# A change to a kernel

A Trainium2 kernel in Tile for eight cores. Each change is traced through the code before it is run; then its result is given, and at the end why.

## The inputs

From the reference program:

~~~python
D_MODEL = 1024
BATCH = 1
SEQ = 256
DEPTH = 2
N_HEADS = 8
HEAD_DIM = 128
N_KV_HEADS = 2
Q_PER_KV = N_HEADS // N_KV_HEADS
ATTN_WIDTH = N_HEADS * HEAD_DIM
KV_WIDTH = N_KV_HEADS * HEAD_DIM
IDX_HEADS = 8
IDX_DIM = 64
TOPK_MAX = 256
Q_BLOCK = 128
ROPE_THETA = 500000.0
ROPE_FRACTION = 4
SSD_EXPAND = 2
SSD_INNER = SSD_EXPAND * D_MODEL
SSD_HEAD_DIM = 64
SSD_HEADS = SSD_INNER // SSD_HEAD_DIM
SSD_GROUPS = 4
SSD_HEADS_PER_GROUP = SSD_HEADS // SSD_GROUPS
SSD_STATE = 128
SSD_CONV = 4
SSD_CHUNK = 128
SSD_CONV_DIM = SSD_INNER + 2 * SSD_GROUPS * SSD_STATE
FFN_DIM = 2816
FFN_CONV = 3
NORM_EPS = 1e-6
IN_SPLITS = (ATTN_WIDTH, KV_WIDTH, KV_WIDTH, IDX_HEADS * IDX_DIM, IDX_DIM, IDX_HEADS,
             SSD_INNER, SSD_CONV_DIM, SSD_HEADS, D_MODEL, D_MODEL)
IN_COLS = (ATTN_WIDTH + 2 * KV_WIDTH + IDX_HEADS * IDX_DIM + IDX_DIM + IDX_HEADS
           + SSD_INNER + SSD_CONV_DIM + SSD_HEADS + 2 * D_MODEL)
kernel_name = 'hybrid_dsa_ssd_convffn'
~~~

The reference program's inputs, by name, type and shape, before any split over the cores:

~~~text
x: bfloat16 [1, 256, 1024]
norm_mix_w: bfloat16 [2, 1024]
w_in: bfloat16 [2, 1024, 9320]
ssd_conv_w: bfloat16 [2, 4, 3072]
ssd_conv_b: bfloat16 [2, 3072]
ssd_dt_bias: bfloat16 [2, 32]
ssd_a_log: bfloat16 [2, 32]
ssd_d: bfloat16 [2, 32]
ssd_norm_w: bfloat16 [2, 2048]
w_proj_attn: bfloat16 [2, 1024, 1024]
w_proj_ssd: bfloat16 [2, 2048, 1024]
w_out: bfloat16 [2, 1024, 1024]
norm_ffn_w: bfloat16 [2, 1024]
ffn_w_up: bfloat16 [2, 1024, 5632]
ffn_conv_w: bfloat16 [2, 3, 5632]
ffn_conv_b: bfloat16 [2, 5632]
ffn_w_down: bfloat16 [2, 2816, 1024]
norm_final_w: bfloat16 [1024]
~~~

## The kernel

This version passes the check below. Parts that the changes do not touch are left out, as marked.

~~~python
import numpy as np
import ml_dtypes
import concourse.bass as bass
from concourse import mybir
A = mybir.ActivationFunctionType
O = mybir.AluOpType
X = mybir.AxisListType.X
BF = mybir.dt.bfloat16
F32 = mybir.dt.float32
ALL8 = ("core_a", "core_b", "hbm")
GROUPS = [list(range(8))]
EPS = 1e-6
SCALE = 128 ** -0.5
NEG = -1.0e30
def input_shard_spec():
    return {
        "ssd_dt_bias": (None, ALL8),
        "ssd_a_log": (None, ALL8),
        "ssd_d": (None, ALL8),
        "ssd_norm_w": (None, ALL8),
        "w_proj_attn": (None, None, ALL8),
        "w_proj_ssd": (None, ALL8, None),
# ... lines 23 to 27 left out
def _rope(rot, reps, width, seq):
    half = rot // 2
    inv = 500000.0 ** (-np.arange(0, rot, 2, dtype=np.float32) / rot)
    ang = np.arange(seq, dtype=np.float32)[None, :] * inv[:, None]
    c1, s1 = np.cos(ang), np.sin(ang)
    cos = np.ones((width, seq), np.float32)
# ... lines 34 to 40 left out
    return np.tile(cos, (reps, 1)), np.tile(sin, (reps, 1)), np.kron(np.eye(reps, dtype=np.float32), perm)
def _consts():
    bf = ml_dtypes.bfloat16
    P = 128
    i = np.arange(P)
    ident = np.eye(P, dtype=np.float32)
    tri1 = (i[:, None] <= i[None, :]).astype(np.float32)
    neg = np.where(tri1 > 0, 0.0, -30000.0)
    negi = NEG * ident
    ca, sa, pa = _rope(32, 1, 128, 256)
    ci, si, pi = _rope(16, 2, 64, 256)
    sel32 = (i[:, None] % 32 == np.arange(32)[None, :]).astype(np.float32)
    ones = np.ones((P, P), np.float32)
    mj = (i[:, None] // 32 == np.arange(4)[None, :]).astype(np.float32)
    mj8 = np.concatenate([mj, mj], 1)
    trio = np.concatenate([tri1, np.ones((P, P), np.float32)], 1)
    cb = np.concatenate([ident, pi, sel32, mj8, negi, trio, neg, pa[:, :32], ones], 1)
    cf = np.concatenate([ci, si], 1)[:16]
    c32 = np.concatenate([ca, sa], 1)[:32]
    t = np.arange(256)
    cm = np.where(t[None, :] <= t[:, None], 0.0, 1.0).astype(np.float32)
    own = np.stack([np.concatenate([16 * c + np.arange(16), 128 + 16 * c + np.arange(16)]) for c in range(8)])
    cmo = cm[own.reshape(-1)]
    tab = np.concatenate([np.concatenate([ci[:, o], si[:, o]], 1) for o in own], 1)
    f32 = np.float32
    return cb.astype(bf), cf.astype(f32), c32.astype(f32), cmo.astype(bf), tab.astype(f32)
def kernel(tc, ins, outs):
    nc = tc.nc
    V, S, T, G = nc.vector, nc.scalar, nc.tensor, nc.gpsimd
    out = outs[0]
    cb_np, cf_np, c32_np, cm_np, tab_np = _consts()
    cb_d = nc.inline_tensor(cb_np, name="cbf")
    cf_d = nc.inline_tensor(cf_np, name="cff")
    c32_d = nc.inline_tensor(c32_np, name="c32")
    cm_d = nc.inline_tensor(cm_np, name="cmk")
    tab_d = nc.inline_tensor(tab_np, name="ctab")
    pid = nc.sync.partition_id()
    pidv = nc.vector.partition_id()
    pidg = nc.gpsimd.partition_id()
    pgv = pidv // 2
    w_in = ins["w_in"]
    E = mybir.EngineType
    import contextlib
    es = contextlib.ExitStack()
    with es:
        cp = es.enter_context(tc.sbuf_pool(name="consts", bufs=1))
        wp = es.enter_context(tc.sbuf_pool(name="weights", bufs=1))
        ap_ = es.enter_context(tc.sbuf_pool(name="acts", bufs=1))
        pp = es.enter_context(tc.psum_pool(name="psum", bufs=1))
        es.enter_context(tc.manual_schedule(engines={E.PE, E.DVE, E.Activation, E.Pool, E.SP}))
        def ps(shape, dt=F32, name="ps"):
            return pp.tile(shape, dt, name=name, tag="ps", bufs=8)
        def sb(shape, dt, name, bufs=1, tag=None):
            return ap_.tile(shape, dt, name=name, tag=tag or name, bufs=bufs)
        def dma(o, i):
            return nc.sync.dma_start(out=o, in_=i)
        fz = cp.tile([128, 256], BF, name="fz")
        V.memset(fz[:], 0.0)
        def fill(n):
            p = ps([128, 256], F32, "pfill")
            for _ in range(n):
                T.matmul(p[:], fz[:, 0:128], fz[:], start=True, stop=True)
        prowN = cp.tile([8, 128], BF, name="prowN")
        prowB = cp.tile([14, 128], BF, name="prowB")
        prowA = cp.tile([12, 256], BF, name="prowA")
        prowF = cp.tile([16, 352], BF, name="prowF")
# ... lines 107 to 109 left out
        NI = 128 + 128 + 32 + 8 + 128
        cbi = cp.tile([128, NI], BF, name="cbi")
        cbr = cp.tile([128, cb_np.shape[1] - NI], BF, name="cbr")
        S.dma_start(out=cbi[:], in_=cb_d[:, 0:NI])
        dma(prowN[:, :], ins["norm_mix_w"][0, :].rearrange("(k c) -> k c", c=128))
        for b in range(2):
            dma(x_tok[:, b, :], ins["x"][0, 128 * b:128 * b + 128, :])
        S.preload_act_table_set("natural_log_exp_and_others")
        cf = cp.tile([128, 2, 256], F32, name="cf")
        G.memset(cf[:, 0, :], 1.0)
        G.memset(cf[:, 1, :], 0.0)
        for hh in range(2):
            G.dma_start(out=cf[64 * hh:64 * hh + 16].rearrange("p a b -> p (a b)"), in_=cf_d[:, :])
        cosq = cp.tile([128, 2, 32], F32, name="cosq")
        G.dma_start(out=cosq[:].rearrange("p a b -> p (a b)"), in_=tab_d[:, bass.ds(pidg * 64, 64)])
        inv = cp.tile([32, 256], BF, name="inv")
        G.dma_start(out=inv[:], in_=cm_d[bass.ds(pidg * 32, 32), :])
        G.dma_start(out=prowB[10:12, :], in_=ins["norm_mix_w"][:, bass.ds(pidg * 128, 128)])
        G.dma_start(out=prowB[12:14, :], in_=ins["norm_ffn_w"][:, :])
        G.dma_start(out=prowA[10:12, :], in_=ins["ssd_norm_w"][:, :])
        dsm = cp.tile([128, 3, 2, 4], BF, name="dsm")
        for k, nm in enumerate(("ssd_dt_bias", "ssd_a_log", "ssd_d")):
            G.dma_start(out=dsm[:, k], in_=ins[nm][:, :].unsqueeze(0).broadcast_to([128, 2, 4]))
        Wt = [{}, {}]
        def after(inst, gate):
            tc.add_manual_dep(inst.ins, gate.ins.name, mybir.DependencyInfo(mybir.DependencyClass.Sync, mybir.DependencyReason.DATA), reason="load paced")
        def wload(l, key, gate=None):
            W = Wt[l]
            p = pid
            def d(o, i):
                inst = nc.sync.dma_start(out=o, in_=i)
                if gate is not None:
                    after(inst, gate)
            def wl(key, cols, off):
                t = wp.tile([128, 8, cols], BF, name=f"{key}{l}", tag=key)
                W[key] = t
                d(t[:, :, :], w_in[l, :, off].rearrange("(k p) n -> p k n", p=128))
            kv = p // 4
            if key == "kiw":
                wl("kiw", 72, slice(2048, 2120))
            elif key == "iq":
                wl("iq", 512, slice(1536, 2048))
            elif key == "xs":
                wl("xs", 256, bass.ds(p * 256 + 4168, 256))
            elif key == "bc":
                wl("bc", 128, bass.ds((p % 2) * 512 + (p // 2) * 128 + 6216, 128))
            elif key == "vdt":
                t = wp.tile([128, 8, 132], BF, name=f"vdt{l}", tag="vdt")
                W["vdt"] = t
                d(t[:, :, 128:132], w_in[l, :, bass.ds(p * 4 + 7240, 4)].rearrange("(k p) n -> p k n", p=128))
                d(t[:, :, 0:128], w_in[l, :, bass.ds(kv * 128 + 1280, 128)].rearrange("(k p) n -> p k n", p=128))
            elif key == "q":
                wl("q", 128, bass.ds(p * 128, 128))
            elif key == "k":
                wl("k", 128, bass.ds(kv * 128 + 1024, 128))
            elif key == "z":
                wl("z", 256, bass.ds(p * 256 + 2120, 256))
            elif key == "ga":
                wl("ga", 128, bass.ds(p * 128 + 7272, 128))
            elif key == "gs":
                wl("gs", 128, bass.ds(p * 128 + 8296, 128))
            elif key == "pa":
                W["pa"] = wp.tile([128, 8, 128], BF, name=f"wpa{l}", tag="wpa")
                d(W["pa"][:], ins["w_proj_attn"][l, :, :].rearrange("(k p) n -> p k n", p=128))
            elif key == "ps":
                W["ps"] = wp.tile([128, 2, 1024], BF, name=f"wps{l}", tag="wps")
                d(W["ps"][:], ins["w_proj_ssd"][l, :, :].rearrange("(k p) n -> p k n", p=128))
            elif key == "wo":
                W["wo"] = wp.tile([128, 8, 128], BF, name=f"wo{l}", tag="wo")
                d(W["wo"][:], ins["w_out"][l, :, :].rearrange("(k p) n -> p k n", p=128))
            elif key in ("up0", "up1"):
                q = int(key[2])
                if q == 0:
                    W["up"] = wp.tile([128, 8, 704], BF, name=f"up{l}")
                d(W["up"][:, :, 352 * q:352 * q + 352], ins["ffn_w_up"][l, :, bass.ds(p * 352 + 2816 * q, 352)].rearrange("(k p) n -> p k n", p=128))
            elif key in ("dn0", "dn1", "dn2"):
                t_ = int(key[2])
                if t_ == 0:
                    W["dn"] = wp.tile([128, 3, 8, 128], BF, name=f"dn{l}")
                m = 128 if t_ < 2 else 96
                d(W["dn"][0:m, t_], ins["ffn_w_down"][l, :, :].rearrange("(r x) n -> x r n", r=8)[128 * t_:128 * t_ + m])
        wload(0, "kiw")
        wload(0, "iq")
        dma(cbr[:], cb_d[:, NI:])
        bco = (pid % 2) * 512 + (pid // 2) * 128
        dma(prowB[0:8, :], cw[:, :, bass.ds(bco + 2048, 128)].rearrange("l j c -> (l j) c"))
        dma(prowB[8:10, :], cbias[:, bass.ds(bco + 2048, 128)])
        dma(prowA[0:8, :], cw[:, :, bass.ds(pid * 256, 256)].rearrange("l j c -> (l j) c"))
        dma(prowA[8:10, :], cbias[:, bass.ds(pid * 256, 256)])
        cs32 = cp.tile([32, 2, 256], F32, name="cs32")
        dma(cs32[:].rearrange("p a b -> p (a b)"), c32_d[:, :])
        for key in ("vdt", "bc", "k", "q", "xs", "z", "ps", "ga", "gs", "pa"):
            wload(0, key)
        xo_tok = cp.tile([128, 2, 128], BF, name="xo_tok")
        offs = {}
        for t_, lst in ((cbi, (("id", 128), ("pi", 128), ("sel", 32), ("mj", 8), ("negi", 128))), (cbr, (("trio", 256), ("neg", 128), ("pa", 32), ("ones", 128)))):
            o = 0
            for nm, n in lst:
                offs[nm] = t_[:, o:o + n]
                o += n
        idb, trio, negm, negi, pa, pi, sel, ones_b, mj8 = (offs[k] for k in ("id", "trio", "neg", "negi", "pa", "pi", "sel", "ones", "mj"))
        ci, si = cf[:, 0, :], cf[:, 1, :]
        ones_f = cp.tile([128, 128], F32, name="ones_f")
        V.memset(ones_f[:], 1.0)
        hneg8 = cp.tile([128, 2, 4], F32, name="hneg8")
        V.memset(hneg8[:], -0.5)
        hneg = hneg8[:, 0, 0:2]
        U = [cp.tile([128, 259], BF, name=f"u{i}") for i in range(3)]
        FU = {(q, t_): cp.tile([128 if t_ < 2 else 96, 258], BF, name=f"fu{q}{t_}") for q in range(2) for t_ in range(3)}
# ... lines 219 to 222 left out
        qibd = cp.tile([128, 4, 64], BF, name="qibd")
        V.memset(qibd[:], 0.0)
        idf = cp.tile([128, 128], F32, name="idf")
        V.tensor_copy(idf[:], idb)
        xh = sb([128, 8, 256], BF, "xh", 2)
        pnm = ps([128, 32], BF, "ptp")
        ss0 = sb([128, 2], F32, "ss0")
        fill(18)
        T.transpose(pnm[:, 0:8], prowN[:, :], idb[0:8, 0:8])
        pcN = cp.tile([128, 8], F32, name="pcN")
        V.tensor_copy(pcN[:], pnm[:, 0:8])
        pcB = cp.tile([128, 14], F32, name="pcB")
        for k in range(8):
# ... lines 236 to 238 left out
            if k in (1, 3, 5):
                S.activation(xh[:, k, :], p[:], A.Copy, scale=pcN[:, k:k + 1])
            else:
                V.tensor_scalar(xh[:, k, :], p[:], pcN[:, k:k + 1], None, O.mult)
        junk = sb([128, 8, 256], BF, "junk", 1, "pBd")[:].rearrange("p (b c) t -> p b (c t)", b=2)
        for b in range(2):
            S.activation(junk[:, b], x_tok[:, b, :], A.Square, accum_out=ss0[:, b:b + 1])
        fill(5)
        nfin = cp.tile([128, 128], BF, name="nfin")
        ca, sa = cs32[:, 0, :], cs32[:, 1, :]
        pcA = cp.tile([128, 2, 12], F32, name="pcA")
        pcF = cp.tile([128, 3, 16], F32, name="pcF")
        dgs = [{}, {}]
        dsf = cp.tile([128, 3, 2, 4], F32, name="dsf")
        negA = cp.tile([128, 2, 4], F32, name="negA")
        nhalf = cp.tile([128, 2], F32, name="nhalf")
        def params1():
            p = ps([128, 14], BF, "ptpb")
            T.transpose(p[:], prowB[:, :], idb[0:14, 0:14])
            V.tensor_copy(pcB[:], p[:])
            p = ps([128, 2, 12], BF, "ptpa")
            for a in range(2):
                T.transpose(p[:, a, :], prowA[:, 128 * a:128 * a + 128], idb[0:12, 0:12])
            V.tensor_copy(pcA[:], p[:])
        def params1b():
            V.tensor_scalar(nhalf[:], pcB[:, 12:14], 0.5, None, O.mult)
        def params2():
            p = ps([128, 3, 16], BF, "ptpf")
            for a in range(3):
                n = 128 if a < 2 else 96
                T.transpose(p[0:n, a, :], prowF[:, 128 * a:128 * a + n], idb[0:16, 0:16])
            V.tensor_copy(pcF[:, 0:2, :], p[:, 0:2, :])
            V.tensor_copy(pcF[0:96, 2, :], p[0:96, 2, :])
        def conv_col(l, t_, j):
            return pcA[:, t_, 4 * l + j:4 * l + j + 1] if t_ < 2 else pcB[:, 4 * l + j:4 * l + j + 1]
        def snw_col(l, pr):
            return pcA[:, pr, 10 + l:11 + l]
        def f_col(l, q, t_, j):
            r = (3 * l + j) * 2 + q
            n = 128 if t_ < 2 else 96
            return pcF[0:n, t_, r:r + 1]
        def f_bias(l, q, t_):
            r = 12 + 2 * l + q
            n = 128 if t_ < 2 else 96
            return pcF[0:n, t_, r:r + 1]
        def diag(eng, o_, i_, col):
            if eng is S:
                S.activation(o_, i_, A.Copy, scale=col)
            else:
                eng.tensor_scalar(o_, i_, col, None, O.mult)
        def conv_diags(l, eng, tiles):
            D = dgs[l]
            if "cd" not in D:
                D["cd"] = cp.tile([128, 12, 128], BF, name=f"cd{l}")
            for t_ in tiles:
                for j in range(4):
                    D["c", t_, j] = D["cd"][:, 4 * t_ + j, :]
                    diag(eng, D["c", t_, j], idb, conv_col(l, t_, j))
        def d_diags(l, eng):
            D = dgs[l]
            dd = cp.tile([128, 2, 128], BF, name=f"dd{l}")
            for pr in range(2):
                D["d", pr] = dd[:, pr, :]
                for hh in range(2):
                    r0 = 64 * hh
                    h = 2 * pr + hh
                    diag(eng, dd[r0:r0 + 64, pr, :], idb[r0:r0 + 64, :], dsf[r0:r0 + 64, 2, l, h:h + 1])
        FDIAG = [(0, 0), (0, 1), (0, 2), (1, 1), (1, 2)]
        def ffn_diags(l, eng, which=FDIAG):
            D = dgs[l]
            if "fd" not in D:
                D["fd"] = cp.tile([128, 18, 128], BF, name=f"fd{l}")
# ... lines 311 to 321 left out
        def rstd_act(v, shape, name):
            lnv = sb(shape, F32, name + "_l", 2)
            S.activation(lnv[:], v, A.Ln)
            r = sb(shape, F32, name + "_r", 2)
            last_act[0] = S.activation(r[:], lnv[:], A.Exp, scale=-0.5)
            return r
        def rstd_pow(v, name):
            r = sb([128, 2], F32, name + "_r", 2)
            G.tensor_tensor(r[:], v, hneg, O.pow)
            return r
        def bcast_d(r, name):
            d = sb([128, 2, 128], F32, name + "_d", 2)
            for b in range(2):
                V.tensor_scalar(d[:, b, :], idf[:], r[:, b:b + 1], None, O.mult)
            return d
        def bcast_p(d, name):
            p = ps([128, 256], F32, name + "_p")
            for b in range(2):
                T.matmul(p[:, 128 * b:128 * b + 128], ones_f[:], d[:, b, :], start=True, stop=True)
            f = sb([128, 256], F32, name + "_f", 2)
            S.copy(f[:], p[:])
            return f
        class Exchange:
            def __init__(self, stream, outs, n):
                self.cm = tc.collective(replica_groups=GROUPS, shared_outs=outs, sems=n, stream=stream)
                self.cc = self.cm.__enter__()
                self.sems = list(self.cc.sems)
            def send(self, dsts, srcs, pat):
                sem = self.sems.pop(0)
                n = sum(self.cc.remote_dma_broadcast_einops(d, s, remote_sem=sem, **pat) for d, s in zip(dsts, srcs))
                self.cc.wait_inc(sem, n, acquire=list(dsts))
            def close(self):
                self.cm.__exit__(None, None, None)
        AGP = dict(repeat="R p f -> S p R f")
        A2A = dict(rearrange="R p (S a) f -> S p (R a) f")
        wki2 = [None]
        def make_wki2(l):
            wki2[0] = sb([128, 8, 2, 64], BF, "wki2")
            V.tensor_copy(wki2[0][:], Wt[l]["kiw"][:, :, 0:64].unsqueeze(2).broadcast_to([128, 8, 2, 64]))
        last_red = [None]
        def ss_sum(s8, name):
            tot = sb([128, 2], F32, name + "_sst", 2)
            last_red[0] = V.tensor_reduce(out=tot[:], in_=s8[:].rearrange("p r b -> p b r"), axis=X, op=O.add)
            return tot[:]
        def sum_a2a(dst, dg=None):
            p = ps([128, 256], F32, "a2s")
            for b in range(2):
                for r in range(8):
                    rhs = idb if dg is None else dg[:, b, r // 2, :]
                    T.matmul(p[:, 128 * b:128 * b + 128], dst[:, r, 128 * b:128 * b + 128], rhs, start=r == 0, stop=r == 7)
            return p
        def proj_evac(p, src, b, hf):
            sv = src[:].rearrange("p s (b d) -> p s b d", b=2)
            pv = p[:].rearrange("p (s d) -> p s d", s=4)
            o_ = sv[:, 4 * hf:4 * hf + 4, b, :]
            if hf == 0:
                V.tensor_copy(o_, pv)
            else:
                S.copy(o_, pv)
        def new_src(name):
            return sb([128, 8, 256], BF, name + "_src", 1, "a2src")
        for l in range(2):
            W, D = Wt[l], dgs[l]
            def lin(w, n=128, c0=0, name="lin", src=None, hook=None):
                p = ps([n, 256], F32, name)
                src = xh if src is None else src
                for k in range(8):
                    if hook is not None and k == 4:
                        hook()
                    T.matmul(p[:], w[:, k, c0:c0 + n], src[:, k, :], start=k == 0, stop=k == 7)
                return p
            bcall = sb([128, 8, 256], BF, "bcall", 1, "a2dst")
            msk0 = sb([128, 128], BF, "msk0")
            msk1 = sb([128, 256], BF, "msk1")
            aall = sb([128, 8, 256], BF, "aall", 1, "mall")
            y8 = sb([128, 8, 2], F32, "y_ss8")
            bdst = sb([128, 8, 256], BF, "pB_dst", 1, "pBd")
            mall = sb([128, 8, 256], BF, "mall", 1, "mallb")
            ex = Exchange("m", [bcall[:], msk0[:], msk1[:], aall[:], y8[:], bdst[:], mall[:]], 6)
            if l == 0:
                make_wki2(0)
            xq = sb([128, 8, 2, 16], BF, "xq")
            V.tensor_copy(xq[:].rearrange("p k b t -> p (k b) t"),
                          xh[:].rearrange("p k (b t) -> p (k b) t", b=2)[:, :, bass.ds(pidv * 16, 16)])
            xqf = xq[:].rearrange("p k b t -> p k (b t)")
            xq4 = sb([128, 8, 4, 32], BF, "xq4")
            V.tensor_copy(xq4[:], xqf.unsqueeze(2).broadcast_to([128, 8, 4, 32]))
            if l == 0:
                v0 = sb([128, 2], F32, "v0")
                V.tensor_scalar(v0[:], ss0[:], 1.0 / 1024, EPS, O.mult, O.add)
                vsum = v0[:]
            else:
                vsum = ss_sum(s8x, "m")
                for key in ("q", "bc", "xs", "z", "ps", "ga"):
                    wload(1, key, last_red[0])
            rs = rstd_act(vsum, [128, 2], "rx")
            rd = sb([128, 2, 128], F32, "rsx_d", 2)
            for b in range(2):
                S.activation(rd[:, b, :], idf[:], A.Copy, scale=rs[:, b:b + 1])
            pki = lin(wki2[0][:].rearrange("p k a c -> p k (a c)"), name="pki")
            kir = sb([128, 256], BF, "kir")
# ... lines 423 to 431 left out
            def k_swap():
                p = ps([128, 256], F32, "psw")
                T.matmul(p[:], pi, kir[:], start=True, stop=True)
                if l == 1:
                    return p
                V.tensor_tensor(t2[:], p[:], si, O.mult)
            if l == 0:
# ... lines 439 to 445 left out
            wic = sb([128, 2], F32, "wic")
            V.tensor_reduce(out=wic[:], in_=wim[:], axis=X, op=O.add)
            wsel = sb([128, 2, 32], BF, "wsel")
            for g in range(2):
                V.tensor_scalar(wsel[:, g, :], sel, wic[:, g:g + 1], None, O.mult)
            qir = sb([128, 4, 32], BF, "qir")
            S.copy(qir[:], pq[:])
            if l == 1:
                psw = k_swap()
            rsb = bcast_p(rd, "rsx")
            pqs = ps([128, 4, 32], F32, "pqs")
            T.matmul(pqs[:].rearrange("p a b -> p (a b)"), pi, qir[:].rearrange("p a b -> p (a b)"), start=True, stop=True)
            q1 = sb([128, 4, 32], F32, "q1")
            cq = cosq[:, 0, :].unsqueeze(1).broadcast_to([128, 4, 32])
# ... lines 460 to 463 left out
            ki = sb([128, 256], BF, "ki")
            G.tensor_tensor(ki[:], t1[:], t2[:], O.add)
            q2 = sb([128, 4, 32], F32, "q2")
            V.tensor_tensor(q2[:], pqs[:], sq_, O.mult)
            for e in range(2):
                hp = slice(64 * e, 64 * e + 64)
                V.tensor_tensor(qibd[hp, :, 32 * e:32 * e + 32], q1[hp], q2[hp], O.add)
            xhs = sb([128, 8, 256], BF, "xhs", 1, "mall2")
            if l == 0:
                conv_diags(0, S, (2,))
            for k in range(7):
                G.tensor_tensor(xhs[:, k, :], xh[:, k, :], rsb[:], O.mult)
            if l == 0:
                G.dma_start(out=prowF[0:12, :], in_=fcw[:, :, :].rearrange("l j (w c) -> (l j) w c", w=2)[:, :, bass.ds(pidg * 352, 352)])
                G.dma_start(out=prowF[12:16, :], in_=fcb[:, :].rearrange("l (w c) -> l w c", w=2)[:, :, bass.ds(pidg * 352, 352)])
                G.dma_start(out=nfin[:], in_=ins["norm_final_w"][:].unsqueeze(0).broadcast_to([128, 128]))
            v = sb([128, 2, 128], BF, "v")
            dtr = sb([128, 2, 4], F32, "dtr")
            pvs = []
            for b in range(2):
                p = ps([128, 132], F32, "pv")
                for k in range(8):
                    T.matmul(p[:], xh[:, k, 128 * b:128 * b + 128], W["vdt"][:, k, :], start=k == 0, stop=k == 7)
                pvs.append(p)
            if l == 0:
                V.tensor_copy(dsf[:], dsm[:])
            rel = sb([128, 2, 256], BF, "rel")
            for g in range(2):
                psc = ps([128, 256], F32, "psc")
                for j in range(2):
                    T.matmul(psc[64 * j:64 * j + 64, :], qibd[:, 2 * g + j, :], ki[:], start=True, stop=True)
                if g == 0:
                    S.activation(rel[:, g, :], psc[:], A.Relu)
                else:
                    V.tensor_scalar(rel[:, g, :], psc[:], 0.0, None, O.max)
            if l == 0:
                params1b()
                S.activation(negA[:], dsf[:, 1], A.Exp)
            for b in range(2):
                V.scalar_tensor_tensor(dtr[:, b, :], pvs[b][:, 128:132], rs[:, b:b + 1], dsf[:, 0, l, :], O.mult, O.add)
            nab = sb([128, 2, 4], F32, "nab")
            V.scalar_tensor_tensor(nab[:], dtr[:], -1.0, dtr[:], O.mult, O.min)
            ee = sb([128, 2, 4], F32, "ee")
            S.activation(ee[:], nab[:], A.Exp)
            ll = sb([128, 2, 4], F32, "ll")
            S.activation(ll[:], ee[:], A.Ln, bias=1.0)
            if l == 0:
                V.tensor_scalar(negA[:], negA[:], -1.0, None, O.mult)
            psr = ps([32, 256], F32, "psr")
            qk = {}
            def kproj(hook=None):
                p = lin(W["k"], name="pk", hook=hook)
                kr0 = sb([128, 256], BF, "kr0")
                S.copy(kr0[:], p[:])
                qk["k"] = sb([128, 256], BF, "kraw")
                G.tensor_tensor(qk["k"][:], kr0[:], rsb[:], O.mult)
            def qproj():
                p = lin(W["q"], name="pq")
                qk["q"] = sb([128, 256], BF, "qraw")
                S.copy(qk["q"][:], p[:])
            def scores():
                T.matmul(psr[:], negi[0:32, 0:32], inv[:], start=True, stop=False)
                for g in range(2):
                    T.matmul(psr[:], wsel[:, g, :], rel[:, g, :], start=False, stop=g == 1)
            if l == 0:
                scores()
                kproj()
            else:
                kproj(scores)
            for b in range(2):
                S.activation(v[:, b, :], pvs[b][:, 0:128], A.Copy, scale=rs[:, b:b + 1])
            sc = sb([32, 256], F32, "sc")
            V.tensor_tensor(sc[:], psr[:], rsb[0:32, :], O.mult)
            dt = sb([128, 2, 4], F32, "dt")
            V.scalar_tensor_tensor(dt[:], dtr[:], 0.0, ll[:], O.max, O.add)
            adt = sb([128, 2, 4], BF, "adt")
            V.tensor_tensor(adt[:], dt[:], negA[:, l, :].unsqueeze(1).broadcast_to([128, 2, 4]), O.mult)
            def topk(mid=None):
                m8 = sb([32, 8], F32, "m8", 2)
                V.max(out=m8[:], in_=sc[:])
                if mid is not None:
                    mid()
                V.match_replace(out=sc[:], in_to_replace=m8[:], in_values=sc[:], imm_value=-3.0e38)
            dtm = sb([128, 2, 4], F32, "dtm")
            topk(lambda: V.tensor_scalar(dtm[:], dt[:], 1.0e-37, None, O.max))
            topk(lambda: V.tensor_tensor(xhs[:, 7, :], xh[:, 7, :], rsb[:], O.mult))
            lnd = sb([128, 2, 4], F32, "lnd")
            S.activation(lnd[:], dtm[:], A.Ln)
            S.preload_act_table_set("exp_and_others")
            qproj()
            if l == 0:
                conv_diags(0, S, (0,))
            def rope(nm):
                raw = qk[nm]
                p = ps([32, 256], F32, "psw2")
                T.matmul(p[:], pa, raw[:], start=True, stop=True)
                pc = sb([32, 256], F32, "rc" + nm)
                S.copy(pc[:], p[:])
                a1 = sb([32, 256], F32, "ra" + nm)
                G.tensor_tensor(a1[:], raw[0:32, :], ca, O.mult)
                a2 = sb([32, 256], F32, "rb" + nm)
                G.tensor_tensor(a2[:], pc[:], sa, O.mult)
                G.tensor_tensor(raw[0:32, :], a1[:], a2[:], O.add)
            def lin_u(t_):
                wn, c0 = (("xs", 0), ("xs", 128), ("bc", 0))[t_]
                p = lin(W[wn], 128, c0, "pu", xhs)
                S.copy(U[t_][:, 3:259], p[:])
            LL = sb([128, 4, 384], BF, "LL")
            nacs = sb([128, 2, 4], F32, "nacs")
            pac = []
            def cumsum():
                p = ps([128, 2, 4], F32, "pac")
                T.matmul(p[:].rearrange("p a b -> p (a b)"), trio[:, 0:128], adt[:].rearrange("p a b -> p (a b)"), start=True, stop=True)
                pac.append(p)
            def decay(h):
                def ab(sbk):
                    return adt[:, sbk, h:h + 1].broadcast_to([128, 128])
                p = ps([128, 384], F32, "pR")
                T.matmul(p[:, 0:256], ab(0), trio, start=True, stop=False)
                T.matmul(p[:, 0:128], idb, negm, start=False, stop=False)
                T.matmul(p[:, 128:256], ab(1), trio[:, 0:128], start=False, stop=True)
                T.matmul(p[:, 256:384], ab(1), trio[:, 0:128], start=True, stop=False)
                T.matmul(p[:, 256:384], idb, negm, start=False, stop=True)
                S.activation(LL[:, h, 128:384], p[:, 0:256], A.Exp, bias=nacs[:, 0, h:h + 1])
                S.activation(LL[:, h, 0:128], p[:, 256:384], A.Exp, bias=nacs[:, 1, h:h + 1])
            cs = [sb([128, 256], BF, f"cv{t_}") for t_ in range(3)]
            cvp = {}
            def conv(t_):
                p = ps([128, 256], F32, "pcv")
                rows, n = (prowA[:, 128 * t_:128 * t_ + 128], 12) if t_ < 2 else (prowB[:, :], 14)
                T.matmul(p[:], rows, idb[0:n, 8 + l:9 + l].broadcast_to([n, 256]), start=True, stop=False)
                for j in range(4):
                    T.matmul(p[:], D["c", t_, j], U[t_][:, j:j + 256], start=False, stop=j == 3)
                cvp[t_] = p
                ths[t_] = tanh2(p)
            ths = {}
            def tanh2(p):
                th = sb([128, 256], F32, "th", 4)
                S.activation(th[:], p[:], A.Tanh, scale=0.5)
                return th
            def silu2(p, th, o_):
                return V.scalar_tensor_tensor(o_, th[:], 1.0, p[:], O.add, O.mult)
            def mid_nacs():
                V.scalar_tensor_tensor(nacs[:], pac[0][:], -1.0, lnd[:], O.mult, O.add)
            def bc_send():
                ex.send([bcall[:]], [cs[2][:]], AGP)
            lin_u(2)
            cumsum()
            topk()
            topk(mid_nacs)
            rope("k")
            decay(0)
            conv(2)
            if l == 0:
                conv_diags(0, S, (1,))
            cv2 = []
            topk(lambda: cv2.append(silu2(cvp[2], ths[2], cs[2][:])))
            bc_send()
            if l == 1:
                wload(1, "gs", cv2[0])
            for h in range(1, 4):
                decay(h)
            lin_u(0)
            rope("q")
            lin_u(1)
            for _ in range(3):
                topk()
            mk = sb([32, 256], BF, "mk")
            mk_inst = V.scalar_tensor_tensor(mk[:], sc[:], -2.0e38, inv[:], O.is_gt, O.max)
            ex.send([msk0[:], msk1[:]], [mk[0:16, 0:128], mk[16:32, :]], dict(repeat="R p f -> S (R p) f"))
            mg_t = sb([128, 1], F32, "mg_t")
            mk_inst = G.tensor_copy(mg_t[:], msk1[:, 0:1])
            if l == 0:
                after(dma(xo_tok[:], ins["x"][0, :, bass.ds(pid * 128, 128)].rearrange("(b p) d -> p b d", p=128)), mk_inst)
            for key in (("wo", "up0", "up1") if l == 0 else ("pa", "wo", "up0")):
                wload(l, key, mk_inst)
            if l == 0:
                d_diags(0, S)
            if l == 1:
                xw0 = sb([128, 256], F32, "xw0")
                G.tensor_scalar(xw0[:], xs[:], pcB[:, 13:14], None, O.mult)
            conv(0)
            conv(1)
            def ps_scale(k):
                V.tensor_scalar(W["ps"][:, k, :], W["ps"][:, k, :], snw_col(l, k), None, O.mult)
# ... lines 649 to 651 left out
            silu2(cvp[1], ths[1], cs[1][:])
            bcl = sb([128, 2, 256], BF, "bcl")
            V.tensor_copy(bcl[:], bcall[:, bass.ds(pgv * 2, 2), :])
            qT, kT = qk["q"], qk["k"]
            sqs_ = sb([128, 2], F32, "sqs")
            V.tensor_scalar(sqs_[:], rs[:], SCALE, None, O.mult)
            rec = sb([128, 2], F32, "rec")
            att = {}
            def lg_mm(b):
                n = 128 * (b + 1)
                p = ps([128, n], F32, "plg")
                T.matmul(p[:], qT[:, 128 * b:128 * b + 128], kT[:, 0:n], start=True, stop=False)
                T.matmul(p[:], negi, (msk0 if b == 0 else msk1)[:], start=False, stop=True)
                return p
            def softmax(b, p):
                n = 128 * (b + 1)
                mx = sb([128, 1], F32, "mx", 2)
                nb = sb([128, 1], F32, "nb", 2)
                pe = sb([128, n], F32, f"pe{b}")
                sm = sb([128, 1], F32, "sm", 2)
                V.reduce_max(mx[:], p[:], axis=X)
                V.scalar_tensor_tensor(nb[:], mx[:], -1.0, sqs_[:, b:b + 1], O.mult, O.mult)
                S.activation(pe[:], p[:], A.Exp, bias=nb[:], scale=sqs_[:, b:b + 1], accum_out=sm[:])
                att[b] = (n, pe, sm)
            pns = {}
            def norm(b):
                n, pe, sm = att[b]
                V.reciprocal(rec[:, b:b + 1], sm[:])
                pn = sb([128, n], BF, f"pn{b}")
                V.tensor_scalar(pn[:], pe[:], rec[:, b:b + 1], None, O.mult)
                pns[b] = pn
            aT = sb([128, 256], BF, "aT")
            def transp(b):
                n = att[b][0]
                ptp = ps([128, n], BF, "ptp2")
                for k in range(b + 1):
                    T.transpose(ptp[:, 128 * k:128 * k + 128], pns[b][:, 128 * k:128 * k + 128], idb)
                pT = sb([128, n], BF, f"pT{b}")
                S.copy(pT[:], ptp[:])
                return pT
            def attend(b, pT):
                po = ps([128, 128], F32, "po")
                for k in range(b + 1):
                    T.matmul(po[:], v[:, k, :], pT[:, 128 * k:128 * k + 128], start=k == 0, stop=k == b)
                return po
            zg = []
            def zproj(t_):
                return lin(W["z"], 128, 128 * t_, "pz", xhs)
            def zgate(t_, p, th):
                zg.append(sb([128, 256], BF, f"zg{t_}"))
                silu2(p, th, zg[t_][:])
            pz0 = zproj(0)
# ... lines 704 to 708 left out
            pcb = ps([128, 384], F32, "pcb")
            T.matmul(pcb[:, 0:128], bcl[:, 0, 128:256], bcl[:, 1, 128:256], start=True, stop=True)
            T.matmul(pcb[:, 128:384], bcl[:, 0, 0:128], bcl[:, 1, :], start=True, stop=True)
            cbs = sb([128, 384], BF, "cbs")
            S.activation(cbs[:], pcb[:], A.Copy, scale=0.25)
# ... lines 714 to 719 left out
            MM = sb([128, 4, 384], BF, "MM")
# ... lines 721 to 726 left out
            def ssd_y(pr):
                p = ps([128, 256], F32, "py")
                T.matmul(p[:], D["d", pr], cs[pr][:], start=True, stop=False)
                for hh in range(2):
                    h = 2 * pr + hh
                    r = slice(64 * hh, 64 * hh + 64)
                    T.matmul(p[r, 128:256], Xt[:, 1, h, :], MM[:, h, 0:128], start=False, stop=False)
                    T.matmul(p[r, :], Xt[:, 0, h, :], MM[:, h, 128:384], start=False, stop=True)
                return p
            def ssd_g(pr, p):
                yg = sb([128, 256], BF, "yg", 2)
                V.tensor_tensor(yg[:], p[:], zg[pr][:], O.mult)
                sq2 = sb([128, 256], BF, "ysq", 2)
                S.activation(sq2[:], yg[:], A.Square)
                sqs.append(sq2)
                yw.append(yg)
# ... lines 743 to 750 left out
            def bproj(i_, k):
                b, hf = i_ // 2, i_ % 2
                T.matmul(pend[i_][:], yw[k][:, 128 * b:128 * b + 128], W["ps"][:, k, 512 * hf:512 * hf + 512], start=k == 0, stop=k == 1)
# ... lines 754 to 784 left out
            def gate(nm):
                p = lin(W[nm], name="pg", src=xhs)
                t_ = sb([128, 256], BF, "t" + nm)
                S.activation(t_[:], p[:], A.Tanh, scale=0.5)
                gt.append(t_)
# ... lines 790 to 822 left out
            xhf = sb([128, 8, 256], BF, "xh", 2)
            s8f = sb([128, 8, 2], F32, "f_ss8")
            acts = {t_: sb([128 if t_ < 2 else 96, 8, 256], BF, f"acall{t_}", 1, ("mall", "a2src", "a2dst")[t_]) for t_ in range(3)}
            if l == 0:
                xhn = sb([128, 8, 256], BF, "xh", 2)
# ... lines 828 to 872 left out
            def up(q, t_, hook=None):
                m = 128 if t_ < 2 else 96
                p = ps([m, 256], F32, "pup")
                for k in range(8):
                    if hook is not None and k == 4:
                        hook_out.append(hook())
                    T.matmul(p[:], W["up"][:, k, 352 * q + 128 * t_:352 * q + 128 * t_ + m], xh[:, k, :], start=k == 0, stop=k == 7)
                return p
            def upe(p, q, t_):
                m = 128 if t_ < 2 else 96
                V.tensor_tensor(FU[q, t_][:, 2:258], p[:], rsb[0:m, :], O.mult)
# ... lines 884 to 989 left out
~~~

## The check

Each version is built for the chip and then run in the instruction-level simulator with its race detector on. The run must end, and the outputs must be finite and agree with the reference within bounds. A version can fail by a data race, a semaphore race, a deadlock, NaN or inf, wrong values, a read of memory that it has not written, or a refusal by the build. The simulator fills memory that was never written with NaN and refuses most reads of bytes that still belong to an earlier tile. Tile gives a tile its slot at its first write; tiles of one tag take their slots in the order in which the code first writes them, while other ready work may be reordered; a deadlock over slots is found when the kernel is built.

## Change 1, to the kernel above

~~~diff
--- before.py
+++ after.py
@@ -60,19 +60,21 @@
     t = np.arange(256)
     cm = np.where(t[None, :] <= t[:, None], 0.0, 1.0).astype(np.float32)
     own = np.stack([np.concatenate([16 * c + np.arange(16), 128 + 16 * c + np.arange(16)]) for c in range(8)])
-    cmo = cm[own.reshape(-1)]
+    cmo = cm[own].reshape(8, 32, 2, 128).transpose(0, 2, 1, 3).reshape(512, 128)
+    tie = -t[None, :] * 2.0 ** -100
     tab = np.concatenate([np.concatenate([ci[:, o], si[:, o]], 1) for o in own], 1)
     f32 = np.float32
-    return cb.astype(bf), cf.astype(f32), c32.astype(f32), cmo.astype(bf), tab.astype(f32)
+    return cb.astype(bf), cf.astype(f32), c32.astype(f32), cmo.astype(bf), tab.astype(f32), tie.astype(bf)
 def kernel(tc, ins, outs):
     nc = tc.nc
     V, S, T, G = nc.vector, nc.scalar, nc.tensor, nc.gpsimd
     out = outs[0]
-    cb_np, cf_np, c32_np, cm_np, tab_np = _consts()
+    cb_np, cf_np, c32_np, cm_np, tab_np, tie_np = _consts()
     cb_d = nc.inline_tensor(cb_np, name="cbf")
     cf_d = nc.inline_tensor(cf_np, name="cff")
     c32_d = nc.inline_tensor(c32_np, name="c32")
     cm_d = nc.inline_tensor(cm_np, name="cmk")
+    tie_d = nc.inline_tensor(tie_np, name="tie")
     tab_d = nc.inline_tensor(tab_np, name="ctab")
     pid = nc.sync.partition_id()
     pidv = nc.vector.partition_id()
@@ -122,8 +124,8 @@
             G.dma_start(out=cf[64 * hh:64 * hh + 16].rearrange("p a b -> p (a b)"), in_=cf_d[:, :])
         cosq = cp.tile([128, 2, 32], F32, name="cosq")
         G.dma_start(out=cosq[:].rearrange("p a b -> p (a b)"), in_=tab_d[:, bass.ds(pidg * 64, 64)])
-        inv = cp.tile([32, 256], BF, name="inv")
-        G.dma_start(out=inv[:], in_=cm_d[bass.ds(pidg * 32, 32), :])
+        inv = cp.tile([64, 128], BF, name="inv")
+        G.dma_start(out=inv[:], in_=cm_d[bass.ds(pidg * 64, 64), :])
         G.dma_start(out=prowB[10:12, :], in_=ins["norm_mix_w"][:, bass.ds(pidg * 128, 128)])
         G.dma_start(out=prowB[12:14, :], in_=ins["norm_ffn_w"][:, :])
         G.dma_start(out=prowA[10:12, :], in_=ins["ssd_norm_w"][:, :])
@@ -191,6 +193,8 @@
         wload(0, "kiw")
         wload(0, "iq")
         dma(cbr[:], cb_d[:, NI:])
+        tie = cp.tile([1, 256], BF, name="tie")
+        dma(tie[:], tie_d[:, :])
         bco = (pid % 2) * 512 + (pid // 2) * 128
         dma(prowB[0:8, :], cw[:, :, bass.ds(bco + 2048, 128)].rearrange("l j c -> (l j) c"))
         dma(prowB[8:10, :], cbias[:, bass.ds(bco + 2048, 128)])
@@ -392,12 +396,12 @@
                 return p
             bcall = sb([128, 8, 256], BF, "bcall", 1, "a2dst")
             msk0 = sb([128, 128], BF, "msk0")
-            msk1 = sb([128, 256], BF, "msk1")
+            msk1 = [sb([128, 128], BF, f"msk1{h}") for h in range(2)]
             aall = sb([128, 8, 256], BF, "aall", 1, "mall")
             y8 = sb([128, 8, 2], F32, "y_ss8")
             bdst = sb([128, 8, 256], BF, "pB_dst", 1, "pBd")
             mall = sb([128, 8, 256], BF, "mall", 1, "mallb")
-            ex = Exchange("m", [bcall[:], msk0[:], msk1[:], aall[:], y8[:], bdst[:], mall[:]], 6)
+            ex = Exchange("m", [bcall[:], msk0[:], msk1[0][:], msk1[1][:], aall[:], y8[:], bdst[:], mall[:]], 6)
             if l == 0:
                 make_wki2(0)
             xq = sb([128, 8, 2, 16], BF, "xq")
@@ -480,36 +484,38 @@
             v = sb([128, 2, 128], BF, "v")
             dtr = sb([128, 2, 4], F32, "dtr")
             pvs = []
-            for b in range(2):
-                p = ps([128, 132], F32, "pv")
-                for k in range(8):
-                    T.matmul(p[:], xh[:, k, 128 * b:128 * b + 128], W["vdt"][:, k, :], start=k == 0, stop=k == 7)
-                pvs.append(p)
-            if l == 0:
-                V.tensor_copy(dsf[:], dsm[:])
+            def vproj():
+                for b in range(2):
+                    p = ps([128, 132], F32, "pv")
+                    for k in range(8):
+                        T.matmul(p[:], xh[:, k, 128 * b:128 * b + 128], W["vdt"][:, k, :], start=k == 0, stop=k == 7)
+                    pvs.append(p)
             rel = sb([128, 2, 256], BF, "rel")
-            for g in range(2):
+            def rel_mm(g):
                 psc = ps([128, 256], F32, "psc")
                 for j in range(2):
                     T.matmul(psc[64 * j:64 * j + 64, :], qibd[:, 2 * g + j, :], ki[:], start=True, stop=True)
-                if g == 0:
-                    S.activation(rel[:, g, :], psc[:], A.Relu)
-                else:
-                    V.tensor_scalar(rel[:, g, :], psc[:], 0.0, None, O.max)
-            if l == 0:
+                V.scalar_tensor_tensor(rel[:, g, :], psc[:], 0.0, rsb[:], O.max, O.mult)
+            if l == 1:
+                vproj()
+            else:
+                fill(5)
+            rel_mm(0)
+            rel_mm(1)
+            if l == 0:
+                V.tensor_copy(dsf[:], dsm[:])
                 params1b()
                 S.activation(negA[:], dsf[:, 1], A.Exp)
-            for b in range(2):
-                V.scalar_tensor_tensor(dtr[:, b, :], pvs[b][:, 128:132], rs[:, b:b + 1], dsf[:, 0, l, :], O.mult, O.add)
-            nab = sb([128, 2, 4], F32, "nab")
-            V.scalar_tensor_tensor(nab[:], dtr[:], -1.0, dtr[:], O.mult, O.min)
-            ee = sb([128, 2, 4], F32, "ee")
-            S.activation(ee[:], nab[:], A.Exp)
             ll = sb([128, 2, 4], F32, "ll")
-            S.activation(ll[:], ee[:], A.Ln, bias=1.0)
-            if l == 0:
-                V.tensor_scalar(negA[:], negA[:], -1.0, None, O.mult)
-            psr = ps([32, 256], F32, "psr")
+            def dt_raw():
+                for b in range(2):
+                    V.scalar_tensor_tensor(dtr[:, b, :], pvs[b][:, 128:132], rs[:, b:b + 1], dsf[:, 0, l, :], O.mult, O.add)
+                nab = sb([128, 2, 4], F32, "nab")
+                V.scalar_tensor_tensor(nab[:], dtr[:], -1.0, dtr[:], O.mult, O.min)
+                ee = sb([128, 2, 4], F32, "ee")
+                S.activation(ee[:], nab[:], A.Exp)
+                S.activation(ll[:], ee[:], A.Ln, bias=1.0)
+            psr = ps([64, 128], F32, "psr")
             qk = {}
             def kproj(hook=None):
                 p = lin(W["k"], name="pk", hook=hook)
@@ -522,31 +528,60 @@
                 qk["q"] = sb([128, 256], BF, "qraw")
                 S.copy(qk["q"][:], p[:])
             def scores():
-                T.matmul(psr[:], negi[0:32, 0:32], inv[:], start=True, stop=False)
-                for g in range(2):
-                    T.matmul(psr[:], wsel[:, g, :], rel[:, g, :], start=False, stop=g == 1)
+                for h in range(2):
+                    r, c = slice(32 * h, 32 * h + 32), slice(128 * h, 128 * h + 128)
+                    T.matmul(psr[r, :], negi[r, r], inv[r, :], start=True, stop=False)
+                    T.matmul(psr[r, :], ones_b[0:1, 0:32], tie[:, c], start=False, stop=False)
+                    for g in range(2):
+                        T.matmul(psr[r, :], wsel[:, g, :], rel[:, g, c], start=False, stop=g == 1)
+            tops = sb([64, 64], F32, "tops")
+            sc = sb([64, 128], F32, "sc")
+            nround = [0]
+            def topk(mid=None):
+                r = nround[0]
+                nround[0] += 1
+                src = psr if r == 0 else sc
+                m8 = tops[:, 8 * r:8 * r + 8]
+                V.max(out=m8, in_=src[:])
+                if mid is not None:
+                    mid()
+                if r < 7:
+                    V.match_replace(out=sc[:], in_to_replace=m8, in_values=src[:], imm_value=-3.0e38)
+            def rev(t):
+                p0 = t[:]
+                (ps_, pn), (fs, fn) = p0.ap
+                return bass.AP(p0.tensor, p0.offset + fs * (fn - 1), [[ps_, pn], [-fs, fn]])
+            def threshold():
+                sw = sb([64, 64], F32, "sw")
+                for h in range(2):
+                    V.tensor_copy(sw[32 * h:32 * h + 32, :], tops[32 - 32 * h:64 - 32 * h, :])
+                hi = sb([64, 64], F32, "hi")
+                V.tensor_tensor(hi[:], tops[:], rev(sw), O.max)
+                thr = sb([64, 1], F32, "thr")
+                V.tensor_reduce(out=thr[:], in_=hi[:], axis=X, op=O.min)
+                return thr
             if l == 0:
                 scores()
+                vproj()
+                topk()
+                V.tensor_scalar(negA[:], negA[:], -1.0, None, O.mult)
                 kproj()
             else:
+                dt_raw()
                 kproj(scores)
+            if l == 0:
+                dt_raw()
             for b in range(2):
                 S.activation(v[:, b, :], pvs[b][:, 0:128], A.Copy, scale=rs[:, b:b + 1])
-            sc = sb([32, 256], F32, "sc")
-            V.tensor_tensor(sc[:], psr[:], rsb[0:32, :], O.mult)
             dt = sb([128, 2, 4], F32, "dt")
-            V.scalar_tensor_tensor(dt[:], dtr[:], 0.0, ll[:], O.max, O.add)
+            dtm = sb([128, 2, 4], F32, "dtm")
             adt = sb([128, 2, 4], BF, "adt")
+            def dt_fin():
+                V.scalar_tensor_tensor(dt[:], dtr[:], 0.0, ll[:], O.max, O.add)
+                V.tensor_scalar(dtm[:], dt[:], 1.0e-37, None, O.max)
+            topk(dt_fin)
+            topk(lambda: V.tensor_tensor(xhs[:, 7, :], xh[:, 7, :], rsb[:], O.mult))
             V.tensor_tensor(adt[:], dt[:], negA[:, l, :].unsqueeze(1).broadcast_to([128, 2, 4]), O.mult)
-            def topk(mid=None):
-                m8 = sb([32, 8], F32, "m8", 2)
-                V.max(out=m8[:], in_=sc[:])
-                if mid is not None:
-                    mid()
-                V.match_replace(out=sc[:], in_to_replace=m8[:], in_values=sc[:], imm_value=-3.0e38)
-            dtm = sb([128, 2, 4], F32, "dtm")
-            topk(lambda: V.tensor_scalar(dtm[:], dt[:], 1.0e-37, None, O.max))
-            topk(lambda: V.tensor_tensor(xhs[:, 7, :], xh[:, 7, :], rsb[:], O.mult))
             lnd = sb([128, 2, 4], F32, "lnd")
             S.activation(lnd[:], dtm[:], A.Ln)
             S.preload_act_table_set("exp_and_others")
@@ -626,13 +661,14 @@
             lin_u(0)
             rope("q")
             lin_u(1)
-            for _ in range(3):
+            while nround[0] < 8:
                 topk()
-            mk = sb([32, 256], BF, "mk")
-            mk_inst = V.scalar_tensor_tensor(mk[:], sc[:], -2.0e38, inv[:], O.is_gt, O.max)
-            ex.send([msk0[:], msk1[:]], [mk[0:16, 0:128], mk[16:32, :]], dict(repeat="R p f -> S (R p) f"))
-            mg_t = sb([128, 1], F32, "mg_t")
-            mk_inst = G.tensor_copy(mg_t[:], msk1[:, 0:1])
+            thr = threshold()
+            mk = sb([64, 128], BF, "mk")
+            V.scalar_tensor_tensor(mk[:], psr[:], thr[:], inv[:], O.is_lt, O.max)
+            mg_t = sb([64, 1], F32, "mg_t")
+            mk_inst = G.tensor_copy(mg_t[:], mk[:, 0:1])
+            ex.send([msk0[:], msk1[0][:], msk1[1][:]], [mk[0:16, :], mk[16:32, :], mk[48:64, :]], dict(repeat="R p f -> S (R p) f"))
             if l == 0:
                 after(dma(xo_tok[:], ins["x"][0, :, bass.ds(pid * 128, 128)].rearrange("(b p) d -> p b d", p=128)), mk_inst)
             for key in (("wo", "up0", "up1") if l == 0 else ("pa", "wo", "up0")):
@@ -661,7 +697,8 @@
                 n = 128 * (b + 1)
                 p = ps([128, n], F32, "plg")
                 T.matmul(p[:], qT[:, 128 * b:128 * b + 128], kT[:, 0:n], start=True, stop=False)
-                T.matmul(p[:], negi, (msk0 if b == 0 else msk1)[:], start=False, stop=True)
+                for h, m in enumerate(msk1 if b else [msk0]):
+                    T.matmul(p[:, 128 * h:128 * h + 128], negi, m[:], start=False, stop=h == b)
                 return p
             def softmax(b, p):
                 n = 128 * (b + 1)
~~~

### Trace

1. The hunks in order.
- `_consts`: `cmo` becomes 512x128, and a new `tie` is added, (1,256) bf16.
- `kernel`: adds the `tie_d` inline tensor.
- `inv` becomes [64,128], loaded at row `pidg * 64`; an SBUF `tie` [1,256] is loaded from SP.
- `msk1` splits into two [128,128] tiles, both in `shared_outs`.
- `vproj`, `rel_mm` and `dt_raw` become functions and are reordered. `rel` is now scaled by `rsb` on Vector, and layer 0 gets `fill(5)`.
- `psr` becomes [64,128] in one bank. `scores` fills two 32-partition halves. `tops`, `rev` and `threshold` are new; `sc` and `topk` are rewritten.
- `dt_fin` and the `negA` negation move.
- `mk` becomes [64,128], read from `psr`, with three send pieces; `mg_t` reads `mk`.
- `lg_mm` adds the mask per 128 columns.

2. Mask table. `cm[own]` is (8,32,256), then `reshape(8, 32, 2, 128).transpose(0, 2, 1, 3)` gives (8,2,32,128). Core c therefore owns rows 64c to 64c+63: rows 0-31 are its 32 queries over keys 0-127, and rows 32-63 are the same queries over keys 128-255. For core 7 the slice is 448..511, inside 512. `inv` is written by that DMA before any read.

3. `tie`. `-t * 2.0 ** -100` for t up to 255 needs 8 significant bits, so bf16 holds it exactly, and it is a normal number. It is DMA-written as [1,256] on partition 0. `ones_b[0:1, 0:32]` lies in `cbr`, loaded just before it on SP. Does it disturb real scores? A nonzero score of ordinary size absorbs it; a zero score becomes ordered by key index, as the old first-match replacement ordered it.

4. Selection arithmetic. Calls to `topk`, layer 0: one after `vproj`, two with `dt_fin` and xhs, then plain, `mid_nacs` and silu make 6; `while nround[0] < 8` adds 2. Layer 1: 5, then 3. Columns 8r..8r+7 for r = 0..7 fill all 64 columns of `tops`. At r=0 the source is `psr`, and `match_replace` first writes `sc`; at r=7 there is no replacement. `sw[0:32]` takes `tops[32:64]` and `sw[32:64]` takes `tops[0:32]`. With both lists descending, the minimum over i of max(a_i, b_(63-i)) is the 64th largest of the union. The old code also made eight rounds of 8.

5. Early queries. A query with fewer than 64 valid keys gets a threshold of about -1e30. Valid scores are above it, and masked ones are covered by `O.max` with `inv`. Masked ties are therefore harmless.

6. `rev`. The AP begins at offset + 63 and steps -1 for 64 elements, inside the `sw` row. The Trainium skill's SBUF page takes later dims as element steps along the partition, and reports a backward read. `tops` and `sw` both start at partition 0, so the two-input quadrant hazard does not arise. How Tile's access history treats a hand-built AP is not printed; the writer and the reader are both Vector.

7. Vector operands. `rel_mm` reads `psc` (PSUM) and `rsb` (SBUF): one PSUM tensor. The `mk` instruction reads `psr`, pointer scalar `thr`, and SBUF `inv`, again one PSUM tensor. Its comparison uses fp32 values copied exactly into `tops`. These are legal.

8. Does the longer life of `psr` block the eight `ps` slots? It is now live until `mk`. Tiles after it in layer 0, up to `mk`, are pv, pv, pk, pq, pu, pac, psw2, pR, pcv, then pR three times, pu, psw2 and pu. The pvs go at `dt_raw` and the `v` copies; pk, pq, pu, psw2 and pR go by Scalar reads; pac goes at `mid_nacs`; pcv goes at silu. With a free pool, `psr`, pac and pcv are the long holders, leaving five slots. None of the Scalar releases needs `mk`. No slot cycle appears.

9. dt order. Layer 0: `vproj`, topk, negation of `negA`, `kproj`, `dt_raw`, `dt_fin`, then `adt`. `dsf` is copied before `dt_raw`. `ll` is written by Scalar inside `dt_raw` and awaited in `dt_fin`; `dtm` precedes `lnd`. Layer 1 runs `vproj` before `rel_mm` and `dt_raw` before `kproj(scores)`. Every reader follows its writer in the code.

10. Sends. Rows 0-15 of `mk` are first-block queries on keys 0-127 (msk0); rows 16-31 are second-block queries on the same keys; rows 48-63 are second-block queries on keys 128-255. Rows 32-47 are wholly causal-masked and not needed. Eight cores times 16 rows fill 128. It stays one send, so the six semaphores still suffice. `mg_t` no longer waits for arrival, but `lg_mm` itself reads the masks after `acquire`.

11. `lg_mm`. For b=1 the first matmul starts all 256 columns; the two masks then add to 0-127 and 128-255. No second start clears anything. The unstopped columns match the pattern of `decay`.

12. `scores`, on PE. h=0: `negi[0:32,0:32]` by `inv[0:32]` is on row tile 0, the K=1 tie is on row tile 0, then come two K=128 matmuls. h=1: `T.matmul(psr[r, :], negi[r, r], inv[r, :], start=True, stop=False)` has operands at partitions 32-63, hence row tile 32, column tile 32. Next comes `T.matmul(psr[r, :], ones_b[0:1, 0:32], tie[:, c], start=False, stop=False)`, with operands at partition 0, hence row tile 0, same output partitions 32-63, same bank.

13. Are those two kept apart? The start in quadrant 1 leaves quadrant 0's bits alone, so accumulation itself is right. Ordering is another matter: both are on PE, and queue order is all they get. The Trainium skill's PSUM page says different row tiles may not access one PSUM bank at the same time, that software must synchronise them, and that such writes into one bank x quadrant raise a collision at 4 or more columns; here there are 128. Its tensor-engine page says matmuls on distinct row groups run concurrently, starting about 4 ns apart.

14. Does anything intervene? No wait, no other engine's read and no full-height matmul stands between the two instructions. Tile's bank tracking leaves two TensorE writes to queue order, which does not cover different row tiles of one tiling mode that write one bank x quadrant. The old `scores` had K=32 at row 0, followed by K=128 matmuls that use every row group, so it had no pair of disjoint row tiles. The same pair recurs in both layers.

15. Weighing. Selection, sends, slots and dt order close. What remains is the unordered pair of writes to partitions 32-63 of `psr`, from row tiles 32 and 0, present on every schedule. It would be met at the first `scores` of layer 0, provided the detector models row tiles. The forecast is a PSUM bank conflict there; the doubt is whether the simulator treats PE queue order as sufficient.

Verdict before the run: it fails with a data race (chance of passing: 42 in 100).

### Result

The version failed with a data race.

~~~text
concourse.bass_interp.WorkerRaceCondition: Worker process crashed during simulation: 1 (exit code 1), 2 (exit code 1), 3 (exit code 1), 4 (exit code 1), 5 (exit code 1), 6 (exit code 1), 7 (exit code 1), 8 (exit code 1)
Worker 1 raised bass_rust.PsumBankConflict: PSUM bank conflict (core 0): PE WRITE(psr_431) and the earlier PE WRITE(psr_431) both use PSUM bank 3, partitions 32-63, and nothing orders them: the earlier instruction is PE instruction #216 and engine PE is only synchronized with PE instructions through #206. PSUM collision: two Tensor Engine matmuls from different row tiles (stationary operands at SBUF partitions 32 and 0, tiling mode 32x32) write the same PSUM bank quadrant (partitions 32-63 and 32-63) without ordering. The PE array runs different row tiles of one tiling mode concurrently; on tr [cut]
Prior Instruction I-438 :  PE Matmult out=[dt.float32@psr_431_set+4096:[[128, 32], [1, 128]]] in=[dt.bfloat16@inv_135_set+4096:[[128, 32], [1, 128]], dt.bfloat16@cbi_121_set+13896:[[424, 32], [1, 32]]] start_tensor_calc=True stop_tensor_calc=False tile_size=(32, 32) tile_position=(32, 32) ldweights=False  layer=timed_kernel
Current Instruction I-439 :  PE Matmult out=[dt.float32@psr_431_set+4096:[[128, 32], [1, 128]]] in=[dt.bfloat16@tie_149_set+128:[[256, 1], [1, 128]], dt.bfloat16@cbr_122_set+416:[[544, 1], [1, 32]]] start_tensor_calc=False stop_tensor_calc=False tile_size=(32, 32) tile_position=(0, 32) ldweights=False  layer=timed_kernel
Prior Instruction Traceback:
File "kernel.py", line 564, in kernel
scores()
File "kernel.py", line 533, in scores
T.matmul(psr[r, :], negi[r, r], inv[r, :], start=True, stop=False)
~~~

## Trying a fix

Steps 12 to 14 found this fault: I-438 is the `negi[r, r]` matmul at tile_position (32, 32), I-439 the `tie` matmul at (0, 32), both on `psr` partitions 32-63, bank 3. The tie's operands must start at partition 32 when `h` is 1.

~~~diff
--- before.py
+++ after.py
@@ -194,6 +194,7 @@
         wload(0, "iq")
         dma(cbr[:], cb_d[:, NI:])
-        tie = cp.tile([1, 256], BF, name="tie")
-        dma(tie[:], tie_d[:, :])
+        tie = cp.tile([64, 256], BF, name="tie")
+        for h in range(2):
+            dma(tie[32 * h:32 * h + 1, :], tie_d[:, :])
         bco = (pid % 2) * 512 + (pid // 2) * 128
         dma(prowB[0:8, :], cw[:, :, bass.ds(bco + 2048, 128)].rearrange("l j c -> (l j) c"))
@@ -532,5 +533,5 @@
                     r, c = slice(32 * h, 32 * h + 32), slice(128 * h, 128 * h + 128)
                     T.matmul(psr[r, :], negi[r, r], inv[r, :], start=True, stop=False)
-                    T.matmul(psr[r, :], ones_b[0:1, 0:32], tie[:, c], start=False, stop=False)
+                    T.matmul(psr[r, :], ones_b[32 * h:32 * h + 1, 0:32], tie[32 * h:32 * h + 1, c], start=False, stop=False)
                     for g in range(2):
                         T.matmul(psr[r, :], wsel[:, g, :], rel[:, g, c], start=False, stop=g == 1)
~~~

Both 32x32 matmuls of a half now use one row tile, 0 or 32, where queue order suffices; the `h` = 0 pair already passed so. `tie` still takes 512 bytes per partition, and only its written rows 0 and 32 are read. One more load runs on SP. The run stopped at the first `scores`, so the reversed operand of `threshold`, the three-piece send and the rounding of the scaled `rel` are still untested. These carry most of the doubt. Chance of passing: 77 in 100.

The patched version passed the check.

The run confirms that one row tile for the mask and the tie of each half ends the conflict, and that `rev`, the three-piece send and the scaled `rel` pass; it was not run on a chip. The patch cures the fault; it costs one small extra load and gives up no part of the change. "The tie's operands must start at partition 32" is too strong: a zero-padded `tie` of 128 rows against full-height `ones_b` is another place to mend, untested.

## Why change 1 failed

The deciding rule stands in the message and in the Trainium skill's PSUM page: different row tiles of one tiling mode may not write one bank quadrant unordered. Before the change, `scores` had a single small matmul, on row tile 0, and the matmuls after it used every row group. The fault is one that a chip would meet: the page reports error 1004 for such writes at 4 or more fp32 columns per matmul, and these have 128 (this version was not run on a chip).

The trace in hindsight. The forecast was right. Steps 12 to 14 decided it: they quote the two matmuls and give the quadrant and both row tiles.

Step 8 stands: a deadlock over slots is found at the build, and this version was built and reached the simulator; the patched version keeps `psr` live until `mk` as well.

The doubt in step 15, whether PE queue order suffices, is settled by the message: between different row tiles of one tiling mode that write the same PSUM bank quadrant it does not. Step 6 left the tracking of the hand-built `rev` AP open; the patched version keeps `rev`, so the check accepts it. No second fault showed.

To carry over. When a matmul group is split over 32-partition halves, work out the row tile of each matmul from its operands' start partition and height. Small-K matmuls of one tiling mode on disjoint row tiles that write one PSUM bank quadrant are not ordered by the PE queue.
